# Transformer block: mLSTM and windowed attention branches, MLP and gated embedding

A Trainium2 kernel in Tile, and a series of changes to it. Each change is traced through the code, then its result is given.

The kernel runs one block over 512 tokens of width 1024 in four row tiles, with an mLSTM branch and a sliding-window attention branch that are gated, summed and projected, then a squared-ReLU MLP, a gated embedding term and a final norm. Most weight matmuls take F32R operands: `split` writes a rounded high part on ScalarE and the remainder on VectorE, and `pairs` lists three of the four products, which `chain` sums in PSUM. Several projections use a seven-product block scheme (`seven`, `down`) to save matmuls. Tiles come from tagged pools such as "act" (34 slots of 512 columns), "big" (two), "lm", "tk", "vs" and the PSUM tags "g", "t" and "a"; a tile gets its slot at its first write, and Tile generates the waits between engines. The mLSTM part builds each head's weights in `ml_weights`, one head ahead of `ml_out`, with the branch projections interleaved.

## The inputs

The reference program's inputs, by name, type and shape:

~~~text
x: float32 [1, 512, 1024]
p: float32 [1, 1, 512, 256]
norm_mix_g: float32 [1, 1024]
w_in: float32 [1, 1024, 6664]
conv_qk: float32 [1, 4, 1024]
b_if: float32 [1, 8]
mlstm_norm_g: float32 [1, 1024]
sinks: float32 [1, 16]
w_branch_a: float32 [1, 1024, 1024]
w_branch_b: float32 [1, 1024, 1024]
w_out: float32 [1, 1024, 1024]
norm_mlp_g: float32 [1, 1024]
w_up: float32 [1, 1024, 4096]
w_down: float32 [1, 4096, 1024]
norm_ple_g: float32 [1, 1024]
w_ple_gate: float32 [1, 1024, 1024]
w_ple_proj: float32 [1, 256, 1024]
final_norm_g: float32 [1024]
~~~

## The kernel

This version passes the check below.

~~~python
from contextlib import ExitStack
import numpy as np
import concourse.bass as bass
import concourse.tile as tile
from concourse import mybir
from concourse._compat import with_exitstack
from concourse.masks import make_identity
F32 = mybir.dt.float32
F32R = mybir.dt.float32r
AF = mybir.ActivationFunctionType
ALU = mybir.AluOpType
AX = mybir.AxisListType
P = 128
S = 512
D = 1024
NT = S // P
KT = D // P
EPS = 1e-6
NEG = -1e30
NH = 4
DV = 256
DFF = 4096
PLE = 256
NACT = 34
WB = 4
WRB = 4
LOOK = 2
LMB = 4
@with_exitstack
def block_kernel(
    ctx: ExitStack,
    tc: tile.TileContext,
    x: bass.AP,
    p: bass.AP,
    w_qkml: bass.AP,
    w_vml: bass.AP,
    w_o: bass.AP,
    w_vsif: bass.AP,
    w_qsw: bass.AP,
    w_ksw: bass.AP,
    w_ga: bass.AP,
    w_gb: bass.AP,
    w_a: bass.AP,
    w_b: bass.AP,
    w_out: bass.AP,
    w_up: bass.AP,
    w_down: bass.AP,
    w_pg: bass.AP,
    w_pp: bass.AP,
    g_mix: bass.AP,
    g_ml: bass.AP,
    g_mlp: bass.AP,
    g_ple: bass.AP,
    g_fin: bass.AP,
    conv: bass.AP,
    b_if: bass.AP,
    sinks: bass.AP,
    out: bass.AP,
):
    nc = tc.nc
    V, A, G, T = nc.vector, nc.scalar, nc.gpsimd, nc.tensor
    def pool(stack, name, **kw):
        return stack.enter_context(tc.tile_pool(name=name, bufs=1, reuse_waits="tile", **kw))
    PSUM = bass.MemoryType.PSUM
    st_s, st_a, st_p = ctx.enter_context(ExitStack()), ctx.enter_context(ExitStack()), ctx.enter_context(ExitStack())
    cp = pool(ctx, "cp")
    wp = pool(ctx, "wp")
    bp = pool(ctx, "bp")
    ap = pool(st_a, "ap")
    c1 = pool(st_s, "c1", side="right")
    sp = pool(st_s, "sp", side="right")
    pp = pool(st_p, "pp", space=PSUM)
    n_names = [0]
    def nm(s):
        n_names[0] += 1
        return f"{s}_{n_names[0]}"
    def ps_g():
        return pp.tile([P, 512], F32, tag="g", bufs=2, name=nm("psg"))
    def ps_t():
        return pp.tile([P, 512], F32, tag="t", bufs=2, name=nm("pst"))
    def ps_a():
        return pp.tile([P, 1024], F32, tag="a", bufs=2, name=nm("psa"))
    def four_a():
        a0, a1 = ps_a(), ps_a()
        return [a0[:, :512], a0[:, 512:], a1[:, :512], a1[:, 512:]]
    def act_f(n="f"):
        return ap.tile([P, 512], F32, tag="act", bufs=NACT, name=nm(n))
    def act_r(n="r"):
        return ap.tile([P, 512], F32R, tag="act", bufs=NACT, name=nm(n))
    def act_hl(n="s"):
        return [act_r(n), act_r(n)]
    def big_hl(n):
        hl = [bp.tile([P, KT, 512], F32R, tag="big", bufs=2, name=nm(n)) for _ in range(2)]
        return hl, [[t[:, k, :] for t in hl] for k in range(KT)]
    def tk(n):
        return sp.tile([P, NH * (DV + 1)], F32, tag="tk", bufs=4, name=nm(n))
    def tok_scratch(n="lm"):
        return sp.tile([P, D], F32, tag="lm", bufs=LMB, name=nm(n))
    def small(n, w, bufs=4):
        return cp.tile([P, w], F32, tag=f"{n}{w}", bufs=bufs, name=nm(n))
    def r32(t):
        return t.bitcast(F32)
    def split(dst, src, scale=None):
        if scale is None:
            done = A.copy(dst[0], src)
            V.tensor_sub(dst[1], src, r32(dst[0]))
            return done.ins
        else:
            A.activation(dst[0], src, AF.Copy, scale=scale)
            V.scalar_tensor_tensor(dst[1], src, scale, r32(dst[0]), ALU.mult, ALU.subtract)
    def load_raw(src, n):
        raw = wp.tile([P, 1024], F32, tag="wr", bufs=WRB, name=nm("wr"))
        nc.sync.dma_start(out=raw[:, :n], in_=src)
        return raw
    def load_w(src, n, dims, raw=None):
        if raw is None:
            raw = load_raw(src, n)
        parts = [wp.tile([P, 1024], F32R, tag=t, bufs=WB, name=nm(t))[:, :n] for t in ("wh", "wl")]
        split(parts, raw[:, :n])
        return [q.rearrange("p (k c) -> p k c", k=dims) for q in parts]
    def pairs(a, b):
        return [(a[0], b[0]), (a[0], b[1]), (a[1], b[0])]
    last_mm = [None]
    def chain(ps, ops, first, last, parts=False):
        for i, (l, r) in enumerate(ops):
            last_mm[0] = T.matmul(ps, l, r, start=first and i == 0, stop=last and i == len(ops) - 1, skip_group_check=parts)
    def quads(src, tags):
        t = []
        for i in range(len(tags)):
            if tags[i] == "wr":
                raw = wp.tile([P, 1024], F32, tag="wr", bufs=WRB, name=nm("wr"))[:, :1024]
            else:
                raw = sp.tile([P, 1024], F32, tag=tags[i], bufs=LMB if tags[i] == "lm" else 2, name=nm("wq"))
            nc.sync.dma_start(out=raw, in_=src[i])
            t.append(raw)
        return t
    def mm_T(ps, w, acts, first=True, last=True):
        ops = []
        for k in range(len(acts)):
            ops += pairs([q[:, k, :] for q in w], acts[k])
        chain(ps, ops, first, last)
    def mm_tok(ps, w, acts, m, first=True, last=True):
        ops = []
        for k in range(len(acts)):
            ops += pairs([q[:, m * P : (m + 1) * P] for q in acts[k]], [q[:, k, :] for q in w])
        chain(ps, ops, first, last)
    nc.scalar.preload_act_table_set("sqrt_and_others")
    ident = cp.tile([P, P], F32, name="ident")
    make_identity(nc, ident)
    ones = cp.tile([P, P], F32, name="ones")
    V.memset(ones, 1.0)
    eps_t = cp.tile([P, 1], F32, name="eps_t")
    V.memset(eps_t, EPS)
    zeros4 = c1.tile([4, P], F32, name="zeros4")
    V.memset(zeros4, 0.0)
    band = c1.tile([P, 2 * P], F32, name="band")
    G.memset(band, 0.0)
    G.affine_select(out=band, in_=band, pattern=[[1, 2 * P]], compare_op=ALU.is_gt, fill=NEG, base=0, channel_multiplier=-1)
    G.affine_select(out=band, in_=band, pattern=[[-1, 2 * P]], compare_op=ALU.is_ge, fill=NEG, base=P, channel_multiplier=1)
    tri = c1.tile([P, P], F32, name="tri")
    G.memset(tri, 0.0)
    G.affine_select(out=tri, in_=tri, pattern=[[1, P]], compare_op=ALU.is_ge, fill=NEG, base=0, channel_multiplier=-1)
    def cols(src, n, name, pool=cp):
        t = pool.tile([P, n], F32, name=name)
        nc.sync.dma_start(out=t, in_=src)
        return t
    xt = [tk("xt")[:, :D] for _ in range(NT)]
    def load_x(m, n=1):
        for c in range(n):
            o = slice(c * D // n, (c + 1) * D // n)
            nc.sync.dma_start(out=xt[m][:, o], in_=x[m * P : (m + 1) * P, o])
    grow = tok_scratch("grow")
    V.memset(grow, 0.0)
    nc.sync.dma_start(out=grow[:1, :], in_=g_mix)
    load_x(0, 2)
    vsif = [(0, 3), (3, 3), (6, 2)]
    wv = [load_raw(w_vsif[0, :, k0 * 264 : (k0 + n) * 264], n * 264) for k0, n in vsif]
    load_x(1)
    load_x(2)
    load_x(3)
    bif = c1.tile([P, 8], F32, name="bif")
    nc.sync.dma_start(out=bif, in_=b_if.broadcast_to([P, 8]))
    idle = ps_a()
    def stir(n):
        for i in range(n):
            tc.keep_in_program_order(T.matmul(idle[:, :P], ones, ones, start=True, stop=True))
    stir(9)
    gmix = ps_a()
    for c in range(2):
        T.matmul(gmix[:, c * 512 : (c + 1) * 512], ones, grow[:, c * 512 : (c + 1) * 512], start=True, stop=True)
    stir(4)
    def rstd_of(ss, n):
        w = ss.shape[1]
        sd = small("sd", w)
        A.activation(sd, ss, AF.Sqrt, bias=eps_t, scale=1.0 / n)
        rs = small("rs", w, 5)
        V.reciprocal(rs, sd)
        return rs
    xns = []
    def norm(m):
        xn = tok_scratch("xn")
        ss = small("ss", 1)
        A.activation(xn, xt[m], AF.Square, accum_out=ss)
        rs = rstd_of(ss, D)
        for c in range(2):
            o = slice(c * 512, (c + 1) * 512)
            V.scalar_tensor_tensor(xn[:, o], xt[m][:, o], rs, gmix[:, o], ALU.mult, ALU.mult)
        xns.append(xn)
    vs = []
    gt = c1.tile([P, NT, 8], F32, name="gt")
    h2, hT = big_hl("h")
    hf = []
    def turn(m):
        wide = ps_a() if m == NT - 1 else None
        for kq in range(2):
            ps = wide[:, kq * 512 : (kq + 1) * 512] if wide is not None else ps_t()
            for k in range(4):
                T.transpose(ps[:, k * P : (k + 1) * P], xns[m][:, kq * 512 + k * P : kq * 512 + (k + 1) * P], ident)
            done = split(
                [t[:, 4 * kq : 4 * kq + 4, m * P : (m + 1) * P] for t in h2],
                ps.rearrange("p (k c) -> p k c", k=4),
            )
        return done
    def values(m):
        ps = ps_g()
        for (k0, n), w in zip(vsif, wv):
            mm_tok(ps[:, :264], w, hT[k0 : k0 + n], m, first=k0 == 0, last=k0 == 6)
        t = sp.tile([P, 256], F32, tag="vs", bufs=4, name=nm("vs"))
        A.copy(t, ps[:, :256])
        vs.append(t)
        return V.tensor_add(gt[:, m, :], ps[:, 256:264], bif)
    norm(0)
    turn(0)
    wv = [load_w(None, n * 264, n, raw) for (_, n), raw in zip(vsif, wv)]
    norm(1)
    values(0)
    norm(2)
    turned = turn(1)
    with tc.issue_after(turned):
        norm(3)
    values(1)
    turn(2)
    turn(3)
    values(2)
    gate_in = values(3)
    def proj_T(wd, i, bank=ps_g):
        ps = bank()
        mm_T(ps, load_w(wd[i], KT * P, KT), hT)
        return ps
    HALF = [slice(0, 64), slice(64, 128)]
    kk, kl = [], []
    for i in range(2):
        ps = proj_T(w_ksw, i, ps_t)
        both = [act_r("kk"), act_r("kk")]
        low = [act_r("kl"), act_r("kl")]
        for ab in range(2):
            s, o = HALF[ab], HALF[1 - ab]
            A.copy(both[ab][s, :], ps[s, :])
            V.tensor_sub(low[ab][s, :], ps[s, :], r32(both[ab][s, :]))
            nc.sync.dma_start(out=r32(both[ab])[o, :], in_=r32(both[ab])[s, :])
            nc.sync.dma_start(out=r32(low[ab])[o, :], in_=r32(low[ab])[s, :])
        kk.append(both)
        kl.append(low)
    gml = cols(g_ml, KT, "gml", c1)
    gmlp = cols(g_mlp, KT, "gmlp")
    gple = cols(g_ple, KT, "gple")
    cw = cols(conv, KT * 4, "cw", c1)
    sink = c1.tile([P, 16], F32, name="sink")
    nc.sync.dma_start(out=sink, in_=sinks.broadcast_to([P, 16]))
    dp = pool(ctx, "dp", space=bass.MemoryType.DRAM)
    god = [dp.tile([P, 2, 512], F32, name=nm("god")) for _ in range(4)]
    obanks = []
    def o_bank(i):
        if i in (0, 1, 6, 7):
            return ps_g()
        if i == 2:
            obanks.extend(four_a())
        return obanks[i - 2]
    def o_proj(i):
        ps = proj_T(w_o, i, lambda: o_bank(i))
        t = act_f("sgo")
        A.activation(t, ps, AF.Sigmoid)
        nc.gpsimd.dma_start(out=god[i // 2][:, i % 2, :], in_=t)
    pgi, pgf = ps_t(), ps_t()
    for m in range(NT):
        T.transpose(pgi[:4, m * P : (m + 1) * P], gt[:, m, :4], ident)
        T.transpose(pgf[:4, m * P : (m + 1) * P], gt[:, m, 4:], ident)
    ig = act_f("ig")[:4, :]
    fg = act_f("fg")[:4, :]
    V.tensor_copy(ig, pgi[:4, :])
    V.tensor_copy(fg, pgf[:4, :])
    lf = act_f("lf")[:4, :]
    V.scalar_tensor_tensor(lf, fg, -1.0, fg, ALU.mult, ALU.max)
    A.activation(lf, lf, AF.Exp, scale=-1.0)
    A.activation(lf, lf, AF.Ln, bias=1.0)
    V.scalar_tensor_tensor(lf, fg, 0.0, lf, ALU.min, ALU.subtract)
    mst = act_f("mst")[:4, :]
    V.tensor_tensor_scan(mst, lf, ig, 0.0, ALU.add, ALU.max)
    fl = act_f("fl")[:4, :]
    for c in range(NT):
        V.tensor_tensor_scan(fl[:, c * P : (c + 1) * P], lf[:, c * P : (c + 1) * P], zeros4, 0.0, ALU.add, ALU.add)
    rr = act_f("rr")[:4, :]
    V.tensor_sub(rr, fl, mst)
    rrd = dp.tile([4, 512], F32, name="rrd")
    nc.gpsimd.dma_start(out=rrd, in_=rr)
    gg = [act_f("gg")[:4, :] for _ in range(NT)]
    for t in range(NT):
        sl = slice(t * P, (t + 1) * P)
        V.tensor_sub(gg[t][:, sl], ig[:, sl], fl[:, sl])
        if t:
            V.tensor_scalar_add(gg[t][:, : t * P], gg[t - 1][:, : t * P], fl[:, t * P - 1 : t * P])
    em = act_f("em")[:4, :]
    A.activation(em, mst, AF.Exp, scale=-1.0)
    o_proj(0)
    o_proj(1)
    def h_part(tok, par):
        o = 0 if tok == 2 else 256
        return [[t[:, 2 * k + par - 1, o : o + 256] for t in h2] for k in range(4)]
    def hf_part(tok, par):
        return [hf[t + (2 if tok == 1 else 0)].rearrange("p (k two) c -> p k two c", two=2)[:, :, par - 1, :] for t in range(2)]
    with tc.issue_after(gate_in.ins):
        for m in range(NT):
            hf.append(tk("hf")[:, :D].rearrange("p (k c) -> p k c", k=KT))
            hi, lo = [r32(t[:, :, m * P : (m + 1) * P]) for t in h2]
            V.tensor_add(hf[m], hi, lo)
    A11, A12, A22 = h_part(1, 1), h_part(1, 2), h_part(2, 2)
    def h_sum(name, a, b, op):
        t = sp.tile([P, 4, 256], F32, tag="pT", bufs=2, name=nm(name))
        halves = [t[:, :, :P], t[:, :, P:]]
        for i in range(2):
            V.tensor_tensor(halves[i], a[i], b[i], op)
        return t, halves
    def h_split(t):
        f = []
        for kh in range(2):
            hl = [q.rearrange("p (k c) -> p k c", k=2) for q in act_hl("hS")]
            split(hl, t[:, 2 * kh : 2 * kh + 2, :])
            f += [[q[:, k, :] for q in hl] for k in range(2)]
        return f
    s1, s1h = h_sum("s1", hf_part(2, 1), hf_part(2, 2), ALU.add)
    s2, s2h = h_sum("s2", s1h, hf_part(1, 1), ALU.subtract)
    S2 = h_split(s2)
    S1 = h_split(s1)
    s4, _ = h_sum("s4", hf_part(1, 2), s2h, ALU.subtract)
    s3, _ = h_sum("s3", hf_part(1, 1), hf_part(2, 1), ALU.subtract)
    S3 = h_split(s3)
    S4 = h_split(s4)
    for i in range(2, 5):
        o_proj(i)
    pgc = ps_t()
    with tc.issue_after(last_mm[0].ins):
        for t in range(NT):
            for s in range(t + 1):
                c = (t * NT + s) * 4
                T.transpose(pgc[:, c : c + 4], gg[t][:, s * P : (s + 1) * P], ident[:4, :4])
            c = (NT * NT + t) * 4
            T.transpose(pgc[:, c : c + 4], em[:, t * P : (t + 1) * P], ident[:4, :4])
    gc = c1.tile([P, NT * NT + NT, 4], F32, name="gc")
    for t in range(NT):
        V.tensor_copy(gc[:, t * NT : t * NT + t + 1, :], pgc[:, t * NT * 4 : (t * NT + t + 1) * 4].rearrange("p (a b) -> p a b", b=4))
    V.tensor_copy(gc[:, NT * NT :, :], pgc[:, NT * NT * 4 : (NT * NT + NT) * 4].rearrange("p (a b) -> p a b", b=4))
    for i in range(5, 8):
        o_proj(i)
    vm = []
    for m in range(NT):
        t = tk("vm").rearrange("p (h d) -> p h d", h=NH)
        G.memset(t[:, :, DV : DV + 1], 1.0)
        vm.append(t)
    def seven(form, prod, X, Y, Z, b, post):
        b11, b12, b21, b22 = b
        n = range(len(b11))
        for i in n:
            prod(X, A11, form(b11[i]), i, True)
        post("p1", X)
        for i in n:
            V.tensor_sub(b12[i], b22[i], b12[i])
            V.tensor_add(b11[i], b12[i], b11[i])
        for i in n:
            prod(X, A12, form(b21[i]), i, False, True)
        post("c11", X)
        for i in n:
            V.tensor_sub(b21[i], b21[i], b11[i])
            prod(Z, S2, form(b11[i]), i, True)
            V.tensor_sub(b11[i], b22[i], b11[i])
        post("t21", Z)
        for i in n:
            prod(Z, S1, form(b11[i]), i, False)
        post("t22", Z)
        for i in n:
            prod(Y, S3, form(b12[i]), i, True)
        post("c22", Y)
        for i in n:
            prod(Z, S4, form(b22[i]), i, False, True)
        post("c12", Z)
        for i in n:
            prod(Y, A22, form(b21[i]), i, False, True)
        post("c21", Y)
    def vml():
        raws = quads(w_vml, ["wr", "wr", "lm", "lm", "wr", "wr", "lm", "lm"])
        a, b = ps_a(), ps_a()
        X, Y, Z = [a[:, :512], a[:, 512:]], [b[:, :512], b[:, 512:]], [ps_g(), ps_g()]
        keep = {}
        def prod(ps, f, w, kh, first, last=False):
            for t in range(2):
                ops = []
                for k in range(2):
                    ops += pairs([h[:, t * P : (t + 1) * P] for h in f[2 * kh + k]], [h[:, k, :] for h in w])
                chain(ps[t], ops, first and kh == 0, last and kh == 1, True)
        def post(what, ps):
            for t in range(2):
                if what[0] == "c":
                    half, nh = int(what[1]), int(what[2]) - 1
                    o = vm[t + (2 if half == 1 else 0)][:, 2 * nh : 2 * nh + 2, :DV]
                    src = ps[t].rearrange("p (h d) -> p h d", h=2)
                if what == "p1":
                    keep["p1", t] = act_f("p1")
                    A.copy(keep["p1", t], ps[t])
                elif what == "c11":
                    A.copy(o, src)
                elif what[0] == "t":
                    keep[what, t] = act_f(what)
                    V.tensor_add(keep[what, t], ps[t], keep["p1", t])
                else:
                    k = keep["p1" if what == "c12" else "t" + what[1:], t]
                    V.tensor_add(o, src, k.rearrange("p (h d) -> p h d", h=2))
        seven(lambda r: load_w(None, 1024, 2, r), prod, X, Y, Z, [raws[2 * i : 2 * i + 2] for i in range(4)], post)
    vml()
    def gate_proj(wd):
        out_d = [None] * 4
        for j in range(2):
            raws = quads(wd[4 * j : 4 * j + 4], ["wr"] * 4 if j == 0 else ["pT"] * 2 + ["wr"] * 2)
            a, b = ps_a(), ps_a()
            two = lambda t: t.rearrange("p (n c) -> p n c", n=2)[:, :, :256]
            X, Y, Z = two(a), two(b), [ps_g()[:, :256], ps_g()[:, :256]]
            keep = {}
            res = [sp.tile([P, 2, 512], F32, tag="lm", bufs=LMB, name=nm("gr")) for _ in range(2)]
            def prod(ps, f, w, _, first, last=False):
                for t in range(2):
                    ops = []
                    for k in range(4):
                        ops += pairs([h[:, k, t * P : (t + 1) * P] for h in w], f[k])
                    chain(ps[:, t, :] if ps is not Z else ps[t], ops, first, last, True)
            def add(o, ps, k):
                if ps is Z:
                    for t in range(2):
                        V.tensor_add(o[:, t, :], ps[t], k[:, t, :])
                else:
                    V.tensor_add(o, ps, k)
            def post(what, ps):
                new = lambda: act_f(what).rearrange("p (n c) -> p n c", n=2)
                if what == "p1":
                    keep["p1"] = new()
                    A.copy(keep["p1"], ps)
                elif what[0] == "t":
                    keep[what] = new()
                    add(keep[what], ps, keep["p1"])
                else:
                    half, nh = int(what[1]), int(what[2]) - 1
                    o = res[nh][:, :, 256:] if half == 1 else res[nh][:, :, :256]
                    if what != "c11":
                        k = keep["p1" if what == "c12" else "t" + what[1:]]
                        add(k, ps, k)
                        ps = k
                    A.activation(o, ps, AF.Sigmoid)
            seven(lambda r: load_w(None, 1024, 4, r), prod, X, Y, Z, [raws[i : i + 1] for i in range(4)], post)
            for nh in range(2):
                d = dp.tile([P, 2, 512], F32, name=nm("gd"))
                nc.gpsimd.dma_start(out=d, in_=res[nh])
                out_d[2 * nh + j] = d
        return out_d
    loaded = {}
    def gate_of(put, i):
        if i % 2 == 0:
            loaded[0] = sp.tile([P, 2, 512], F32, tag="pT", bufs=2, name=nm("gl"))
            nc.sync.dma_start(out=loaded[0], in_=put[i // 2])
        return loaded[0][:, i % 2, :]
    gbd = gate_proj(w_gb)
    gad = gate_proj(w_ga)
    qs = {}
    def q_proj(i):
        ps = proj_T(w_qsw, i)
        for ab in range(2):
            s, o = HALF[ab], HALF[1 - ab]
            t = act_r("qs")
            A.copy(t[s, :], ps[s, :])
            V.tensor_sub(t[o, :], ps[s, :], r32(t[s, :]))
            qs[i, ab] = t
    for i in range(4):
        q_proj(i)
    qk = [None] * 8
    def qk_proj(i):
        ps = proj_T(w_qkml, i)
        acc = act_f("acc")
        A.activation(acc, ps, AF.Copy, scale=cw[:, i * 4 + 3 : i * 4 + 4])
        for s in range(1, 4):
            V.scalar_tensor_tensor(
                acc[:, s:], ps[:, : S - s], cw[:, i * 4 + 3 - s : i * 4 + 4 - s], acc[:, s:], ALU.mult, ALU.add
            )
        qk[i] = acc
    def silu(i):
        sg = act_f("sg")
        A.activation(sg, qk[i], AF.Sigmoid)
        V.scalar_tensor_tensor(qk[i], qk[i], P**-0.5 if i < 4 else 1.0, sg, ALU.mult, ALU.mult)
    yb = [None] * 8
    units = [(kp, n, ab) for kp in range(2) for n in range(NT) for ab in range(2)]
    probs = {}
    def swa_probs(kp, n, ab):
        k0 = max(n - 1, 0) * P
        ls = ps_a()
        for g in range(4):
            q = qs[kp * 4 + g, ab]
            o = ls[:, g * 256 : (g + 1) * 256]
            T.matmul(o, q[:, n * P : (n + 1) * P], kk[kp][ab][:, k0 : k0 + 256], start=True, stop=False)
            T.matmul(o, q[:, n * P : (n + 1) * P], kl[kp][ab][:, k0 : k0 + 256], start=False, stop=True)
        W = P if n == 0 else 2 * P
        kv = 2 * kp + ab
        sk = sink[:, kv * 4 : kv * 4 + 4]
        lm3 = tok_scratch().rearrange("p (g k) -> p g k", g=4)[:, :, :W]
        mx = small("mx", 4)
        for g in range(4):
            V.tensor_tensor_reduce(
                lm3[:, g, :], ls[:, g * 256 : g * 256 + W], band[:, 256 - W :], 0.125, sk[:, g : g + 1], ALU.add, ALU.max, mx[:, g : g + 1]
            )
        nmx = small("nmx", 4)
        V.tensor_scalar_mul(nmx, mx, -1.0)
        ds = small("ds", 4)
        V.tensor_sub(ds, sk, mx)
        es = small("es", 4)
        A.activation(es, ds, AF.Exp)
        sm = small("sm", 4)
        for g in range(4):
            A.activation(lm3[:, g, :], lm3[:, g, :], AF.Exp, bias=nmx[:, g : g + 1], accum_out=sm[:, g : g + 1])
        V.tensor_add(sm, sm, es)
        rc = small("rc", 4)
        V.reciprocal(rc, sm)
        V.tensor_tensor(lm3, lm3, rc.unsqueeze(2).broadcast_to([P, 4, W]), ALU.mult)
        probs[kp, n, ab] = lm3
    def swa_out(kp, n):
        nk = 1 if n == 0 else 2
        lm3 = [probs.pop((kp, n, ab)) for ab in range(2)]
        pTs = []
        for j in range(nk):
            pt = ps_a()
            for ab in range(2):
                for g in range(4):
                    c = ab * 512 + g * P
                    T.transpose(pt[:, c : c + P], lm3[ab][:, g, j * P : (j + 1) * P], ident)
            pT = sp.tile([P, 1024], F32, tag="pT", bufs=2, name=nm("pT"))
            A.copy(pT, pt)
            pTs.append(pT)
        o = ps_t()
        for j in range(nk):
            for ab in range(2):
                c = (2 * kp + ab) * 64
                T.matmul(
                    o[HALF[ab], :],
                    vs[n + 1 - nk + j][:, c : c + 64],
                    pTs[j][:, ab * 512 : (ab + 1) * 512],
                    start=j == 0,
                    stop=j == nk - 1,
                )
        for g in range(4):
            if n == 0:
                yb[kp * 4 + g] = act_hl("yb")
            split([t[:, n * P : (n + 1) * P] for t in yb[kp * 4 + g]], o[:, g * P : (g + 1) * P])
    fill = [lambda: qk_proj(0)] + [lambda i=i: q_proj(i) for i in range(4, 8)]
    fill += [lambda i=i: qk_proj(i) for i in (4, 1, 5, 2, 6, 3)]
    for u in range(LOOK):
        swa_probs(*units[u])
    for u in range(16):
        if u % 3 or u < 3:
            fill.pop(0)()
        if u + LOOK < 16:
            swa_probs(*units[u + LOOK])
        if u % 2:
            swa_out(*units[u][:2])
    qk_proj(7)
    for h in range(NH):
        silu(h)
        silu(4 + h)
    hs = [[act_f("hs") for _ in range(2)] for _ in range(NH)]
    hd = c1.tile([P, NH, NT], F32, name="hd")
    hss = c1.tile([P, NH, NT], F32, name="hss")
    wts = {}
    def h_of(h, t):
        return hs[h][t // 2][:, (t % 2) * DV : (t % 2 + 1) * DV]
    def ml_weights(h):
        pr = sp.tile([P, 512], F32, tag="pr", bufs=2, name=nm("pr"))
        nc.sync.dma_start(out=pr, in_=rrd[h : h + 1, :].broadcast_to([P, 512]))
        dg = act_f("dg")
        V.tensor_tensor(
            dg.rearrange("p (t j) -> p t j", t=NT),
            pr.rearrange("p (t j) -> p t j", t=NT),
            tri.unsqueeze(1).broadcast_to([P, NT, P]),
            ALU.add,
        )
        wT = []
        for s in range(NT):
            dm = act_f("dm")
            n0 = s * P
            for t in range(s, NT):
                src = dg if t == s else pr
                A.activation(
                    dm[:, t * P : (t + 1) * P],
                    src[:, t * P : (t + 1) * P],
                    AF.Exp,
                    bias=gc[:, t * NT + s, h : h + 1],
                )
            psc = ps_t()
            T.matmul(psc[:, n0:], qk[4 + h][:, n0 : n0 + P], qk[h][:, n0:], start=True, stop=True)
            V.tensor_mul(dm[:, n0:], psc[:, n0:], dm[:, n0:])
            wT.append(dm)
        wts[h] = wT
    def ml_out(h):
        wT = wts.pop(h)
        for t in range(NT):
            pn = ps_t()
            for s in range(t + 1):
                T.matmul(
                    pn[:, : DV + 1], wT[s][:, t * P : (t + 1) * P], vm[s][:, h, :], start=s == 0, stop=s == t
                )
            A.copy(h_of(h, t), pn[:, :DV])
            V.tensor_copy(hd[:, h, t : t + 1], pn[:, DV : DV + 1])
        den = small("den", NT, 2)
        V.scalar_tensor_tensor(den, hd[:, h, :], -1.0, hd[:, h, :], ALU.mult, ALU.max)
        V.tensor_max(den, den, gc[:, NT * NT :, h])
        rd = small("rd", NT, 3)
        V.reciprocal(rd, den)
        jk = act_f("jk")
        for t in range(NT):
            A.activation(jk[:, :DV], h_of(h, t), AF.Square, scale=rd[:, t : t + 1], accum_out=hss[:, h, t : t + 1])
        return rd
    def ml_norm(heads, rds):
        n = len(heads) * NT
        rs = rstd_of(hss[:, heads[0] : heads[-1] + 1, :].rearrange("p h t -> p (h t)"), DV)
        for j, h in enumerate(heads):
            V.tensor_mul(rs[:, j * NT : (j + 1) * NT], rs[:, j * NT : (j + 1) * NT], rds[j])
            for t in range(NT):
                V.tensor_scalar_mul(h_of(h, t), h_of(h, t), rs[:, j * NT + t : j * NT + t + 1])
    t2 = [None] * 8
    def branch_b(i):
        ps = ps_g()
        mm_T(ps, load_w(w_b[i], KT * P, KT), yb)
        t2[i] = act_f("gb")
        V.tensor_mul(t2[i], ps, gate_of(gbd, i))
    _, ya = big_hl("ya")
    def ya_of(h):
        for i in (2 * h, 2 * h + 1):
            sg = act_f("sy")
            pt = ps_t()
            for t in range(NT):
                T.transpose(pt[:, t * P : (t + 1) * P], h_of(h, t)[:, (i % 2) * P : (i % 2 + 1) * P], ident)
            V.scalar_tensor_tensor(sg, pt, gml[:, i : i + 1], gate_of(god, i), ALU.mult, ALU.mult)
            split(ya[i], sg)
    ml_weights(0)
    rds = []
    for h in range(NH):
        branch_b(2 * h)
        if h + 1 < NH:
            ml_weights(h + 1)
        rds.append(ml_out(h))
        branch_b(2 * h + 1)
        if h == 1:
            ml_norm([0, 1], rds)
        elif h > 1:
            ml_norm([h], rds[h:])
            ya_of(h - 2)
    ya_of(2)
    ya_of(3)
    mg = []
    for i in range(8):
        ps = ps_g()
        mm_T(ps, load_w(w_a[i], KT * P, KT), ya)
        sg = act_f("sga")
        V.tensor_mul(sg, ps, gate_of(gad, i))
        G.tensor_tensor(sg, sg, t2[i], ALU.add)
        m_ = act_hl("mg")
        split(m_, sg)
        mg.append(m_)
    st_s.close()
    st_p.close()
    xp = pool(ctx, "xp", side="right")
    pp = pool(ctx, "pq", space=PSUM)
    XK = xp.tile([P, NT, D], F32, name="xk")
    xk = [XK[:, m, :] for m in range(NT)]
    for m in range(NT):
        nc.sync.dma_start(out=xk[m], in_=x[m * P : (m + 1) * P, :])
    def pair():
        return pp.tile([P, 2, 512], F32, tag="pair", bufs=3, name=nm("psp"))
    def ps_g():
        return pp.tile([P, 512], F32, tag="g", bufs=2, name=nm("psg"))
    def columns_of(dst, k, g):
        ps = pair()[:, 0, :]
        for m in range(NT):
            T.transpose(ps[:, m * P : (m + 1) * P], xk[m][:, k * P : (k + 1) * P], ident)
        split(dst[k], ps, g[:, k : k + 1])
    x1b, x1 = big_hl("x1")
    for nh in range(2):
        if nh == 0:
            a, b = pair(), pair()
            pv = [a[:, 0, :], a[:, 1, :], b[:, 0, :], b[:, 1, :]]
        else:
            a = pair()
            pv = [a[:, 0, :], a[:, 1, :], ps_g(), ps_g()]
        for c in range(4):
            w = load_w(w_out[nh * 4 + c], 2 * 512, 2)
            for m in range(NT):
                mm_tok(pv[m], w, mg[2 * c : 2 * c + 2], m, first=c == 0, last=c == 3)
        for m in range(NT):
            o = xk[m][:, nh * 512 : (nh + 1) * 512]
            V.tensor_add(o, pv[m], o)
        for k in range(4):
            columns_of(x1, 4 * nh + k, gmlp)
    st_a.close()
    st_m, st_n = ExitStack(), ExitStack()
    np_ = pool(st_n, "np")
    mp = pool(st_m, "mp")
    F = lambda: mp.tile([P, 8, 256], F32, tag="F", bufs=1, name=nm("F"))
    A21, A11, A22, A12, S1, S2, S3, S4 = range(8)
    rB = mp.tile([P, 512], F32, name="rB")
    p1 = np_.tile([P, 2, 512], F32, name="p1")
    psr = pair()[:, 0, :]
    for m in range(NT):
        junk = np_.tile([P, 7 * 256], F32, tag="uf", bufs=8, name=nm("junk"))[:, :D]
        ss = small("ss", 1)
        A.activation(junk, xk[m], AF.Square, accum_out=ss)
        dg = mp.tile([P, 512], F32, tag="rt", bufs=3, name=nm("dg"))[:, :P]
        V.tensor_scalar_mul(dg, ident, rstd_of(ss, D))
        T.matmul(psr[:, m * P : (m + 1) * P], ones, dg, start=True, stop=True)
    A.copy(rB, psr)
    def load_down(q):
        raws = []
        for c in range(8):
            if c < 6:
                t = np_.tile([P, 1024], F32, tag="wd", bufs=6, name=nm("wd"))
            else:
                t = wp.tile([P, 1024], F32, tag="wr", bufs=WRB, name=nm("wr"))[:, :1024]
            nc.sync.dma_start(out=t, in_=w_down[q * 8 + c])
            raws.append(t)
        return raws
    def up(q, uf):
        fs = None
        for f in range(8):
            ps = ps_g()
            mm_T(ps, load_w(w_up[q * 8 + f], KT * P, KT), x1)
            a = mp.tile([P, 512], F32, tag="rt", bufs=3, name=nm("rt"))
            V.scalar_tensor_tensor(a, ps, 0.0, rB, ALU.max, ALU.mult)
            if f % 2 == 0:
                fs = F()
            o = 2 * (f % 2)
            A.activation(fs[:, o : o + 2, :].rearrange("p a b -> p (a b)"), a, AF.Square)
            if f % 2:
                hl = [np_.tile([P, 7 * 256], F32R, tag="uf", bufs=8, name=nm("uf")) for _ in range(2)]
                cut = 3 * 256 if f == 7 else 0
                if cut:
                    split([t[:, :cut] for t in hl], fs[:, 1:4, :].rearrange("p a b -> p (a b)"))
                V.tensor_add(fs[:, S1, :], fs[:, A21, :], fs[:, A22, :])
                V.tensor_sub(fs[:, S3, :], fs[:, A11, :], fs[:, A21, :])
                V.tensor_sub(fs[:, S2, :], fs[:, S1, :], fs[:, A11, :])
                V.tensor_sub(fs[:, S4, :], fs[:, A12, :], fs[:, S2, :])
                split([t[:, cut:] for t in hl], fs[:, 1 + cut // 256 :, :].rearrange("p a b -> p (a b)"))
                uf.append(hl)
    def down(q, uf):
        raws = load_down(q)
        b11, b12, b21, b22 = [[raws[4 * kh + i] for kh in range(2)] for i in range(4)]
        X, Y, Z = pair(), pair(), pair()
        def form(raw):
            return load_w(None, 1024, 2, raw)
        def prod(ps, a, w, kh, first, last):
            for t in range(2):
                o = (a - 1) * 256 + t * P
                ops = []
                for k in range(2):
                    ops += pairs([h[:, o : o + P] for h in uf[2 * kh + k]], [h[:, k, :] for h in w])
                chain(ps[:, t, :], ops, first and kh == 0, last and kh == 1, True)
        def acc(ps, toks, n):
            o = XK[:, 2 * toks : 2 * toks + 2, n * 512 : (n + 1) * 512]
            return V.tensor_add(o, ps, o)
        def acc_p1(toks, n):
            if q == 3:
                tc.keep_in_program_order(acc(p1, toks, n))
        for kh in range(2):
            V.tensor_sub(b12[kh], b22[kh], b12[kh])
        for kh in range(2):
            w = form(b11[kh])
            prod(X, A11, w, kh, True, False)
            V.tensor_add(b11[kh], b12[kh], b11[kh])
            w = form(b11[kh])
            prod(Y, S2, w, kh, True, False)
        if q == 0:
            A.copy(p1, X)
        else:
            V.tensor_add(p1, X, p1)
        acc(Y, 1, 1)
        for kh in range(2):
            w = form(b21[kh])
            prod(X, A12, w, kh, False, True)
            V.tensor_sub(b21[kh], b21[kh], b11[kh])
        acc(X, 1, 0)
        for kh in range(2):
            prod(Y, S3, form(b12[kh]), kh, False, False)
        acc(Y, 0, 1)
        acc_p1(0, 1)
        for kh in range(2):
            V.tensor_sub(b11[kh], b22[kh], b11[kh])
            prod(Z, S1, form(b11[kh]), kh, True, False)
        acc(Z, 0, 1)
        acc_p1(1, 1)
        acc_p1(0, 0)
        for kh in range(2):
            prod(Y, A22, form(b21[kh]), kh, False, True)
        acc(Y, 0, 0)
        for kh in range(2):
            prod(Z, S4, form(b22[kh]), kh, False, True)
        acc(Z, 1, 1)
    def ple_rows():
        ep = pool(st_n, "ep")
        pT = [[ep.tile([P, 512], F32R, name=nm("pT")) for _ in range(2)] for _ in range(2)]
        for m in range(NT):
            t = ep.tile([P, PLE], F32, tag="ptok", bufs=4, name=nm("ptok"))
            nc.sync.dma_start(out=t, in_=p[m * P : (m + 1) * P, :])
            ps = ps_g()
            for k in range(2):
                T.transpose(ps[:, k * P : (k + 1) * P], t[:, k * P : (k + 1) * P], ident)
            for k in range(2):
                split([q[:, m * P : (m + 1) * P] for q in pT[k]], ps[:, k * P : (k + 1) * P])
        return pT
    for q in range(4):
        uf = []
        up(q, uf)
        if q == 3:
            st_m.close()
            pT = ple_rows()
        down(q, uf)
    wp0 = load_w(w_pp[0], 2 * 512, 2)
    st_n.close()
    tp = pool(ctx, "tp")
    pe = [tp.tile([P, D], F32, name=nm("pe")) for _ in range(NT)]
    gfin = tp.tile([P, D], F32, name="gfin")
    nc.sync.dma_start(out=gfin, in_=g_fin.broadcast_to([P, D]))
    V.tensor_scalar_mul(gfin, gfin, -(D**0.5) / 8192)
    def ple(nh, w):
        for m in range(NT):
            ps = ps_g()
            mm_tok(ps, w, pT, m)
            evicted = A.copy(pe[m][:, nh * 512 : (nh + 1) * 512], ps)
        return evicted.ins
    x2b, x2 = big_hl("x2")
    for k in range(4):
        columns_of(x2, k, gple)
    ple(0, wp0)
    for k in range(4, 8):
        columns_of(x2, k, gple)
    evicted = ple(1, load_w(w_pp[1], 2 * 512, 2))
    rk = []
    fs = cp.tile([P, NT, 4], F32, name="fs")
    with tc.issue_after(evicted):
        for m in range(NT):
            junk = tp.tile([P, D], F32, tag="junk", bufs=1, name=nm("junk"))
            ss = small("ss", 1)
            A.activation(junk, xk[m], AF.Square, accum_out=ss)
            rk.append(rstd_of(ss, D))
    def tmp(n):
        return tp.tile([P, 512], F32, tag="tmp", bufs=8, name=nm(n))
    def gate(m, c, n, ps):
        sg = tmp("sgp")
        A.activation(sg[:, :n], ps, AF.Sigmoid, scale=rk[m])
        if (m, c) == (NT - 1, D - 256):
            nc.scalar.preload_act_table_set("sqrt_and_others")
        pr = tmp("prod")[:, :n]
        V.tensor_mul(pr, sg[:, :n], pe[m][:, c : c + n])
        part = xk[m][:, c : c + n]
        if m < NT - 1:
            V.tensor_add(part, part, pr)
        else:
            V.scalar_tensor_tensor(part, part, -1.0, pr, ALU.mult, ALU.subtract)
        if c < D - 256:
            A.activation(sg[:, :n], part, AF.Square, accum_out=fs[:, m, c // 256 : c // 256 + 1])
        return part
    def one(n):
        return tp.tile([P, 1], F32, tag=n, bufs=4, name=nm(n))
    def inv_sqrt(ss):
        bits, y, t = one("bits"), one("iy"), one("it")
        I = mybir.dt.int32
        V.tensor_scalar(bits.bitcast(I), ss.bitcast(I), 1, None, ALU.logical_shift_right)
        V.tensor_scalar(y.bitcast(I), bits.bitcast(I), -1.0, float(0x5F3759DF), ALU.mult, ALU.add)
        for three in (3.0, 12.0, 768.0):
            V.tensor_scalar(t, y, y, ss, ALU.mult, ALU.mult)
            V.tensor_scalar(y, t, three, y, ALU.subtract, ALU.mult)
        return y
    def final(m, s, part):
        ss = one("fss")
        V.tensor_tensor_reduce(tmp("sq")[:, :256], part, part, 1.0, s, ALU.mult, ALU.add, ss)
        if m < NT - 1:
            rs = inv_sqrt(ss)
        else:
            sd, rs = one("fsd"), one("frs")
            A.activation(sd, ss, AF.Sqrt, scale=2.0**-26)
            V.reciprocal(rs, sd)
        o = xk[m][:, 512:]
        if m < NT - 1:
            A.activation(zs[m], zs[m], AF.Copy, scale=rs)
            nc.sync.dma_start(out=out[m * P : (m + 1) * P, :512], in_=zs[m])
            V.scalar_tensor_tensor(o, o, rs, gfin[:, 512:], ALU.mult, ALU.mult)
            nc.sync.dma_start(out=out[m * P : (m + 1) * P, 512:], in_=o)
        else:
            V.scalar_tensor_tensor(o, o, rs, gfin[:, 512:], ALU.mult, ALU.mult)
            nc.sync.dma_start(out=out[m * P : (m + 1) * P, 512:], in_=o)
            A.activation(zs[m], zs[m], AF.Copy, scale=rs)
            nc.scalar.dma_start(out=out[m * P : (m + 1) * P, :512], in_=zs[m])
    a, b = pair(), pair()
    pv = [a[:, 0, :], a[:, 1, :], b[:, 0, :], b[:, 1, :]]
    for c in range(4):
        w = load_w(w_pg[c], 2 * 512, 2)
        for m in range(NT):
            mm_tok(pv[m], w, x2[2 * c : 2 * c + 2], m, first=c == 0, last=c == 3)
    zs = []
    for m in range(NT):
        gate(m, 0, 512, pv[m])
        zs.append(tp.tile([P, 512], F32, name=nm("z")))
        V.tensor_mul(zs[m], xk[m][:, :512], gfin[:, :512])
    wg = [load_w(w_pg[4 + c], 2 * 512, 2) for c in range(4)]
    for m in range(NT):
        for o in (0, 256):
            ps = ps_g()[:, :256]
            for c in range(4):
                mm_tok(ps, [q[:, :, o : o + 256] for q in wg[c]], x2[2 * c : 2 * c + 2], m, first=c == 0, last=c == 3)
            part = gate(m, 512 + o, 256, ps)
            if o == 0:
                s = one("fse")
                V.tensor_scalar(s, fs[:, m, :1], fs[:, m, 2:3], D * EPS, ALU.add, ALU.add)
        final(m, s, part)
_ORDER = [
    "x", "p", "w_qkml", "w_vml", "w_o", "w_vsif", "w_qsw", "w_ksw", "w_ga", "w_gb", "w_a", "w_b", "w_out",
    "w_up", "w_down", "w_pg", "w_pp", "g_mix", "g_ml", "g_mlp", "g_ple", "g_fin", "conv", "b_if", "sinks",
]
def _t_form(w, kt=KT):
    k, n = w.shape
    c = k // (kt * P)
    return w.reshape(c, kt, P, n // P, P).transpose(3, 0, 2, 1, 4).reshape(n // P * c, P, kt * P)
def _tok_form(w, kt, width):
    k, n = w.shape
    c = k // (kt * P)
    return w.reshape(c, kt, P, n // width, width).transpose(3, 0, 2, 1, 4).reshape(n // width * c, P, kt * width)
def _halves(w):
    return w.reshape(4, 2, P, 2, 2, 256).transpose(4, 1, 3, 2, 0, 5).reshape(8, P, 1024)
def _quarters(w):
    return w.reshape(2, 2, 2, P, 2, 512).transpose(0, 2, 4, 3, 1, 5).reshape(8, P, 1024)
def _heads(w):
    k = w.shape[0]
    return w.reshape(k, 2, 2, 4, 64).transpose(0, 1, 3, 2, 4).reshape(k, 1024)
def _columns(g):
    return g.reshape(-1, P).T
def _layout(i):
    w = i["w_in"][0]
    down = i["w_down"][0]
    return {
        "x": i["x"][0],
        "p": i["p"][0, 0],
        "w_qkml": _t_form(w[:, 0:1024]),
        "w_vml": _quarters(w[:, 1024:2048]).reshape(2, 4, P, 1024).transpose(1, 0, 2, 3).reshape(8, P, 1024),
        "w_o": _t_form(w[:, 2048:3072]),
        "w_vsif": _tok_form(np.concatenate([w[:, 4360:4616], w[:, 3072:3080]], axis=1), 8, 264),
        "w_qsw": _t_form(_heads(w[:, 3080:4104])),
        "w_ksw": _t_form(w[:, 4104:4360]),
        "w_ga": _halves(w[:, 4616:5640]),
        "w_gb": _halves(w[:, 5640:6664]),
        "w_a": _t_form(i["w_branch_a"][0]),
        "w_b": _t_form(_heads(i["w_branch_b"][0].T).T),
        "w_out": _tok_form(i["w_out"][0], 2, 512),
        "w_up": _t_form(i["w_up"][0]),
        "w_down": np.concatenate([_quarters(down[q * 1024 : (q + 1) * 1024]) for q in range(4)], axis=0),
        "w_pg": _tok_form(i["w_ple_gate"][0], 2, 512),
        "w_pp": _tok_form(i["w_ple_proj"][0], 2, 512),
        "g_mix": i["norm_mix_g"],
        "g_ml": _columns(i["mlstm_norm_g"][0]),
        "g_mlp": _columns(i["norm_mlp_g"][0]),
        "g_ple": _columns(i["norm_ple_g"][0]),
        "g_fin": i["final_norm_g"][None, :],
        "conv": i["conv_qk"][0].reshape(4, KT, P).transpose(2, 1, 0).reshape(P, KT * 4),
        "b_if": i["b_if"],
        "sinks": i["sinks"],
    }
def kernel(**inputs):
    import concourse.bacc as _bacc
    from concourse.bass_utils import run_bass_kernel_spmd as _run
    given = {k: np.asarray(v) for k, v in inputs.items()}
    nc = _bacc.Bacc("TRN2", target_bir_lowering=False, num_devices=1)
    laid = _layout(given)
    arrays, args = {}, []
    for name in _ORDER:
        a = np.ascontiguousarray(laid[name])
        arrays[f"in_{name}"] = a
        args.append(nc.dram_tensor(f"in_{name}", a.shape, mybir.dt.from_np(a.dtype), kind="ExternalInput").ap())
    args.append(nc.dram_tensor("out_0", (S, D), F32, kind="ExternalOutput").ap())
    with tile.TileContext(nc) as tc:
        block_kernel(tc, *args)
    r = _run(nc, [arrays], core_ids=[0])
    return r.results[0]["out_0"].reshape(1, S, D)
~~~

## The check

Each version is built for the chip and then run in the instruction-level simulator with its race detector on. The run must end, and the outputs must be finite and agree with the reference within bounds. A version can fail by a data race (a PSUM bank conflict among them), a semaphore race, a deadlock, NaN or inf, wrong values, a read of memory that it has not written, or a refusal by the build. The simulator fills memory that was never written with NaN and refuses most reads of bytes that still belong to an earlier tile. Tile gives a tile its slot at its first write; tiles of one tag take their slots in the order in which the code first writes them, while other ready work may be reordered; a deadlock over slots is found when the kernel is built.

## Change 1, to the kernel above

~~~diff
--- before.py
+++ after.py
@@ -26,6 +26,7 @@
 WRB = 4
 LOOK = 2
 LMB = 4
+LMW = 1088
 @with_exitstack
 def block_kernel(
     ctx: ExitStack,
@@ -95,7 +96,10 @@
     def tk(n):
         return sp.tile([P, NH * (DV + 1)], F32, tag="tk", bufs=4, name=nm(n))
     def tok_scratch(n="lm"):
-        return sp.tile([P, D], F32, tag="lm", bufs=LMB, name=nm(n))
+        return sp.tile([P, LMW], F32, tag="lm", bufs=LMB, name=nm(n))[:, :D]
+    def head_values():
+        t = sp.tile([P, LMW], F32R, tag="lm", bufs=LMB, name=nm("vh"))[:, : NT * (DV + 1)]
+        return t.rearrange("p (s d) -> p s d", s=NT)
     def small(n, w, bufs=4):
         return cp.tile([P, w], F32, tag=f"{n}{w}", bufs=bufs, name=nm(n))
     def r32(t):
@@ -130,7 +134,7 @@
             if tags[i] == "wr":
                 raw = wp.tile([P, 1024], F32, tag="wr", bufs=WRB, name=nm("wr"))[:, :1024]
             else:
-                raw = sp.tile([P, 1024], F32, tag=tags[i], bufs=LMB if tags[i] == "lm" else 2, name=nm("wq"))
+                raw = tok_scratch("wq") if tags[i] == "lm" else sp.tile([P, 1024], F32, tag=tags[i], bufs=2, name=nm("wq"))
             nc.sync.dma_start(out=raw, in_=src[i])
             t.append(raw)
         return t
@@ -433,7 +437,7 @@
             two = lambda t: t.rearrange("p (n c) -> p n c", n=2)[:, :, :256]
             X, Y, Z = two(a), two(b), [ps_g()[:, :256], ps_g()[:, :256]]
             keep = {}
-            res = [sp.tile([P, 2, 512], F32, tag="lm", bufs=LMB, name=nm("gr")) for _ in range(2)]
+            res = [tok_scratch("gr").rearrange("p (n c) -> p n c", n=2) for _ in range(2)]
             def prod(ps, f, w, _, first, last=False):
                 for t in range(2):
                     ops = []
@@ -594,8 +598,11 @@
             tri.unsqueeze(1).broadcast_to([P, NT, P]),
             ALU.add,
         )
-        wT = []
+        w0, w1, w2, l0, l1 = [act_r("wT") for _ in range(5)]
+        wT = [(w0, l0), (w1[:, : 3 * P], l1[:, : 3 * P]), (w2[:, : 2 * P], w2[:, 2 * P :]), (w1[:, 3 * P :], l1[:, 3 * P :])]
+        vhl = [head_values() for _ in range(2)]
         for s in range(NT):
+            split([v[:, s, :] for v in vhl], vm[s][:, h, :])
             dm = act_f("dm")
             n0 = s * P
             for t in range(s, NT):
@@ -609,16 +616,16 @@
             psc = ps_t()
             T.matmul(psc[:, n0:], qk[4 + h][:, n0 : n0 + P], qk[h][:, n0:], start=True, stop=True)
             V.tensor_mul(dm[:, n0:], psc[:, n0:], dm[:, n0:])
-            wT.append(dm)
-        wts[h] = wT
+            split(wT[s], dm[:, n0:])
+        wts[h] = wT, vhl
     def ml_out(h):
-        wT = wts.pop(h)
+        wT, vhl = wts.pop(h)
         for t in range(NT):
             pn = ps_t()
+            ops = []
             for s in range(t + 1):
-                T.matmul(
-                    pn[:, : DV + 1], wT[s][:, t * P : (t + 1) * P], vm[s][:, h, :], start=s == 0, stop=s == t
-                )
+                ops += pairs([w[:, (t - s) * P : (t - s + 1) * P] for w in wT[s]], [v[:, s, :] for v in vhl])
+            chain(pn[:, : DV + 2], ops, True, True)
             A.copy(h_of(h, t), pn[:, :DV])
             V.tensor_copy(hd[:, h, t : t + 1], pn[:, DV : DV + 1])
         den = small("den", NT, 2)
@@ -643,8 +650,10 @@
         mm_T(ps, load_w(w_b[i], KT * P, KT), yb)
         t2[i] = act_f("gb")
         V.tensor_mul(t2[i], ps, gate_of(gbd, i))
-    _, ya = big_hl("ya")
+    ya = []
     def ya_of(h):
+        if not ya:
+            ya.extend(big_hl("ya")[1])
         for i in (2 * h, 2 * h + 1):
             sg = act_f("sy")
             pt = ps_t()
~~~

The change splits each head's mLSTM weights and values into F32R high and low parts, multiplies them in three-term chains, widens the "lm" slots, and takes `ya` later. Two things are to be checked: whether the `DV + 2` columns of `pn` agree with the columns each slice from `head_values` holds, and whether five `wT` tiles per head find "act" slots within `NACT` without a circular wait.

`head_values` keeps `NT * (DV + 1)` = 1,028 columns of an "lm" tile and splits them by `s=NT`, so `v[:, s, :]` has 257 columns, like the `vm[s][:, h, :]` copied into it. `ml_out` passes `pn[:, : DV + 2]`, 258 columns, and `chain` hands both to `T.matmul`. A matmul computes `lhsT.T @ rhs`, as the Trainium skill's "TensorE: Matmul & The Clock Gate" states, so the output needs as many columns as the moving operand. 258 against 257 is refused at the first matmul of `ml_out(0)`.

At `s = 2` of `ml_weights(2)`, "act" holds 16 `yb`, three `gb`, two tiles of `hs[0]`, head 1's five `wT`, `qk[3]`, `qk[7]`, `dg`, `dm`, `w0`, `l0`, `w1` and `l1`: 34 of 34. `w2` waits; head 1's `wT` wait for `ml_out(1)`, whose copies out of `pn` need `hs[1]`, later in the tag. That is a second fault, a deadlock. Slots are assigned on leaving the `TileContext`, so the width error, raised while `block_kernel` is still being traced, is met first.

Verdict: the build refuses it.

Result: the version was refused by the build.

~~~text
AssertionError: matmul output free dimension mismatch: expected 257 (rhs free dimension), but got 258
  line 1006, in kernel: block_kernel(tc, *args)
  line 670, in block_kernel: rds.append(ml_out(h))
  line 628, in ml_out: chain(pn[:, : DV + 2], ops, True, True)
  line 130, in chain: last_mm[0] = T.matmul(ps, l, r, start=first and i == 0, stop=last and i == len(ops) - 1, skip_group_check=parts)
~~~

## Change 2, to the kernel above

~~~diff
--- before.py
+++ after.py
@@ -21,11 +21,12 @@
 DV = 256
 DFF = 4096
 PLE = 256
-NACT = 34
+NACT = 36
 WB = 4
 WRB = 4
 LOOK = 2
 LMB = 4
+LMW = 1088
 @with_exitstack
 def block_kernel(
     ctx: ExitStack,
@@ -93,9 +94,12 @@
         hl = [bp.tile([P, KT, 512], F32R, tag="big", bufs=2, name=nm(n)) for _ in range(2)]
         return hl, [[t[:, k, :] for t in hl] for k in range(KT)]
     def tk(n):
-        return sp.tile([P, NH * (DV + 1)], F32, tag="tk", bufs=4, name=nm(n))
+        return sp.tile([P, NH * (DV + 2)], F32, tag="tk", bufs=4, name=nm(n))
     def tok_scratch(n="lm"):
-        return sp.tile([P, D], F32, tag="lm", bufs=LMB, name=nm(n))
+        return sp.tile([P, LMW], F32, tag="lm", bufs=LMB, name=nm(n))[:, :D]
+    def head_values():
+        t = sp.tile([P, LMW], F32R, tag="lm", bufs=LMB, name=nm("vh"))[:, : NT * (DV + 2)]
+        return t.rearrange("p (s d) -> p s d", s=NT)
     def small(n, w, bufs=4):
         return cp.tile([P, w], F32, tag=f"{n}{w}", bufs=bufs, name=nm(n))
     def r32(t):
@@ -130,7 +134,7 @@
             if tags[i] == "wr":
                 raw = wp.tile([P, 1024], F32, tag="wr", bufs=WRB, name=nm("wr"))[:, :1024]
             else:
-                raw = sp.tile([P, 1024], F32, tag=tags[i], bufs=LMB if tags[i] == "lm" else 2, name=nm("wq"))
+                raw = tok_scratch("wq") if tags[i] == "lm" else sp.tile([P, 1024], F32, tag=tags[i], bufs=2, name=nm("wq"))
             nc.sync.dma_start(out=raw, in_=src[i])
             t.append(raw)
         return t
@@ -364,7 +368,7 @@
     vm = []
     for m in range(NT):
         t = tk("vm").rearrange("p (h d) -> p h d", h=NH)
-        G.memset(t[:, :, DV : DV + 1], 1.0)
+        G.memset(t[:, :, DV:], 1.0)
         vm.append(t)
     def seven(form, prod, X, Y, Z, b, post):
         b11, b12, b21, b22 = b
@@ -433,7 +437,7 @@
             two = lambda t: t.rearrange("p (n c) -> p n c", n=2)[:, :, :256]
             X, Y, Z = two(a), two(b), [ps_g()[:, :256], ps_g()[:, :256]]
             keep = {}
-            res = [sp.tile([P, 2, 512], F32, tag="lm", bufs=LMB, name=nm("gr")) for _ in range(2)]
+            res = [tok_scratch("gr").rearrange("p (n c) -> p n c", n=2) for _ in range(2)]
             def prod(ps, f, w, _, first, last=False):
                 for t in range(2):
                     ops = []
@@ -594,8 +598,17 @@
             tri.unsqueeze(1).broadcast_to([P, NT, P]),
             ALU.add,
         )
-        wT = []
+        if h < 2:
+            room = bp.tile([P, KT, 512], F32R, tag="big", bufs=2, name=nm("wT"))
+            w0, w1, l0, l1 = [room[:, k, :] for k in range(4)]
+            w2 = [room[:, 4, : 2 * P], room[:, 4, 2 * P :]]
+        else:
+            w0, w1, l0, l1 = [act_r("wT") for _ in range(4)]
+            w2 = [sp.tile([P, 2 * P], F32R, tag="vs", bufs=4, name=nm("wT")) for _ in range(2)]
+        wT = [(w0, l0), (w1[:, : 3 * P], l1[:, : 3 * P]), w2, (w1[:, 3 * P :], l1[:, 3 * P :])]
+        vhl = [head_values() for _ in range(2)]
         for s in range(NT):
+            split([v[:, s, :] for v in vhl], vm[s][:, h, :])
             dm = act_f("dm")
             n0 = s * P
             for t in range(s, NT):
@@ -609,16 +622,16 @@
             psc = ps_t()
             T.matmul(psc[:, n0:], qk[4 + h][:, n0 : n0 + P], qk[h][:, n0:], start=True, stop=True)
             V.tensor_mul(dm[:, n0:], psc[:, n0:], dm[:, n0:])
-            wT.append(dm)
-        wts[h] = wT
+            split(wT[s], dm[:, n0:])
+        wts[h] = wT, vhl
     def ml_out(h):
-        wT = wts.pop(h)
+        wT, vhl = wts.pop(h)
         for t in range(NT):
             pn = ps_t()
+            ops = []
             for s in range(t + 1):
-                T.matmul(
-                    pn[:, : DV + 1], wT[s][:, t * P : (t + 1) * P], vm[s][:, h, :], start=s == 0, stop=s == t
-                )
+                ops += pairs([w[:, (t - s) * P : (t - s + 1) * P] for w in wT[s]], [v[:, s, :] for v in vhl])
+            chain(pn[:, : DV + 2], ops, True, True)
             A.copy(h_of(h, t), pn[:, :DV])
             V.tensor_copy(hd[:, h, t : t + 1], pn[:, DV : DV + 1])
         den = small("den", NT, 2)
@@ -643,8 +656,10 @@
         mm_T(ps, load_w(w_b[i], KT * P, KT), yb)
         t2[i] = act_f("gb")
         V.tensor_mul(t2[i], ps, gate_of(gbd, i))
-    _, ya = big_hl("ya")
+    ya = []
     def ya_of(h):
+        if not ya:
+            ya.extend(big_hl("ya")[1])
         for i in (2 * h, 2 * h + 1):
             sg = act_f("sy")
             pt = ps_t()
~~~

The change splits mLSTM weights and values into F32R halves, pads each head to `DV + 2` columns, and spreads the weights over "big", "act" and "vs" slots. Two things are to be checked: whether every column of `vm` that `split` reads is written and matches the width of `pn`, and whether "big" and "act" slots free up in first-write order for `room`, `wT` and `ya`.

`tk("vm")` gives each head 258 columns. `G.memset(t[:, :, DV:], 1.0)` writes columns 256 and 257, and `post` writes `:DV` of heads `2 * nh` and `2 * nh + 1` for both halves and both `nh`, so all four tiles are full before `split` reads them. The `head_values` slices and `pn[:, : DV + 2]` are also 258 wide, an even count and 1,032 bytes of one bank.

In "big", `h2` is last read by `qk_proj(7)`; the two `room` tiles follow, last read in `ml_out(0)` and `ml_out(1)`, both before `ya_of(0)` writes `ya`. In `ml_weights(3)`, "act" holds 16 `yb`, five `gb`, four `hs` and head 2's four `wT`: 29. `qk[3]`, `qk[7]`, `dg`, `dm`, `w0` and `l0` make 35 of 36, and `split` frees that `dm`. The next `dm` takes its place; its `V.tensor_mul` empties `psc` of `s = 1`, so `psc` of `s = 3` runs and releases both `qk` tiles before `w1` and `l1`. At 33 afterwards, `hs[2]` fits and `ml_out(2)` proceeds. Each head's values take two of the four "lm" slots, for heads 2 and 3 those freed by the `ml_out` of two heads before, and heads 2 and 3 take two "vs" slots each after the last read in `swa_out`.

Verdict: it passes the check.

Result: the version passed the check.

## Change 3, on top of change 2

~~~diff
--- before.py
+++ after.py
@@ -21,7 +21,7 @@
 DV = 256
 DFF = 4096
 PLE = 256
-NACT = 36
+NACT = 34
 WB = 4
 WRB = 4
 LOOK = 2
~~~

The change lowers `NACT` from 36 to 34, leaving two fewer slots for the "act" tag. Two things are to be checked: whether `ml_weights(3)` finds slots for `wT`, `dg` and `dm` while `yb`, `t2`, `hs` and head 2's `wT` are held, and whether no release awaited there depends on an "act" tile first written later, such as `hs[2]` in `ml_out(2)`.

At `s = 0` of `ml_weights(3)`, "act" holds 16 `yb`, five `gb` from `branch_b(0)` to `branch_b(4)`, four `hs` tiles of heads 0 and 1, and head 2's `w0`, `w1`, `l0`, `l1`: 29. `qk[3]`, `qk[7]`, `dg`, `dm` and the new `w0` make 34. `split(wT[s], dm[:, n0:])` next writes `l0`, the 35th tile for 34 slots.

`dm` waits for that same `split`, and `dg` is read again up to `s = 3`. `qk[3]` and `qk[7]` wait for `psc` of `s = 3`, but the two "t" slots hold `psc` of `s = 1` and `s = 2`, each waiting for a `V.tensor_mul` into a `dm` first written after `l0`. Head 2's weights wait for `ml_out(2)`: its `pn` tiles come after those `psc` in "t", and its copies go to `hs[2]`, after `l0` in "act". `yb` waits for `branch_b(7)`, `gb` for the `mg` loop, `hs` for `ya_of` and the new `w0` for `ml_out(3)`, all past further "act" tiles. Every one of the 34 releases lies behind `l0`, so the build finds a deadlock.

Verdict: it deadlocks.

Result: the version deadlocked.

~~~text
DeadlockException: Deadlock detected!
Tile gl_728_4071 (needed by I-4072, InstDMACopy from kernel.py::479) is waiting for a slot of tag 'pT' of pool 'sp' (bufs=2); all of that tag's slots are held by gl_683_3866, gl_720_4025.
Tile pst_701_3918 (needed by I-3919, InstMatmult from kernel.py::623) is waiting for a slot of tag 't' of pool 'pp' (bufs=2); all of that tag's slots are held by pst_697_3899, pst_699_3909.
[cut]
~~~

## Change 4, on top of change 2

~~~diff
--- before.py
+++ after.py
@@ -368,7 +368,7 @@
     vm = []
     for m in range(NT):
         t = tk("vm").rearrange("p (h d) -> p h d", h=NH)
-        G.memset(t[:, :, DV:], 1.0)
+        G.memset(t[:, :, DV : DV + 1], 1.0)
         vm.append(t)
     def seven(form, prod, X, Y, Z, b, post):
         b11, b12, b21, b22 = b
~~~

The change narrows the memset on each `vm` tile from the last two columns of every head to column `DV` alone. Two things are to be checked: whether every column of `vm[s][:, h, :]` that `split` reads in `ml_weights` has been written in that tile, and whether column `DV + 1` of `pn` stays out of everything `ml_out` copies to `hs` and `hd`.

Each head of a `vm` tile has `DV + 2` = 258 columns. `post` writes columns 0 to 255 through `[:, 2 * nh : 2 * nh + 2, :DV]`, and the memset now writes column 256 alone, so column 257 has no writer. In `ml_weights(0)`, `split([v[:, s, :] for v in vhl], vm[s][:, h, :])` reads all 258 columns of head 0.

"tk" has four slots, and the four `hf` tiles held all of them before `vm`. Each `hf` is `tk("hf")[:, :D]` and wrote columns 0 to 1023 of its slot, so column 257 of the `vm` tile still carries bytes of `hf`. The simulator refuses that read in the first `split`.

In `ml_out`, `A.copy(h_of(h, t), pn[:, :DV])` takes columns 0 to 255 and `V.tensor_copy(hd[:, h, t : t + 1], pn[:, DV : DV + 1])` takes column 256. An output column of a matmul depends only on the same column of the moving operand, so column 257 of `pn` reaches neither `hs` nor `hd`. A chip would give the same output; only the simulator's rule on stale bytes is broken.

Verdict: it reads memory that it has not written, or goes out of bounds.

Result: the version read memory that it had not written, or went out of bounds.

~~~text
RuntimeError: Attempt to read data for sbuf tensor vm_146_844 (id: 137) accessed memory that's potentially conflicting with
  - hf_93_569 (line 97, id: 88)
~~~
